# A change to a kernel

A Trainium2 kernel in raw Bass. Each change is traced through the code before it is run; then its result is given, and at the end why.

## The inputs

From the reference program:

~~~python
D_MODEL = 1024
BATCH = 1
SEQ = 256
DEPTH = 1
CHUNK = 64
POOL_GROUPS = 4
POOL_WINDOWS = (2, 4, 8, 16)
POOL_WIDTH = D_MODEL // 2
POOL_GROUP_DIM = POOL_WIDTH // POOL_GROUPS
SB_HEAD_DIM = 64
SB_HEADS = D_MODEL // 128
SB_WIDTH = SB_HEADS * SB_HEAD_DIM
SB_BLOCK = 128
MEM_LEN = 256
X_HEADS = 4
X_HEAD_DIM = D_MODEL // 16
X_WIDTH = X_HEADS * X_HEAD_DIM
N_BRANCHES = 3
D_FF = -(-8 * D_MODEL // (3 * 256)) * 256
RMS_EPS = 1e-6
IN_WIDTH = POOL_WIDTH + 3 * SB_WIDTH + X_WIDTH + N_BRANCHES * D_MODEL
HEAD_DIM = 64
MOBA_HEADS = 8
MOBA_BLOCK = 256
MOBA_TOPK = 3
DSA_HEADS = 8
DSA_MAX_TOPK = 256
IDX_HEADS = 8
IDX_DIM = 64
N_GROUPS = 4
EXPERTS_PER_GROUP = 8
N_EXPERTS = N_GROUPS * EXPERTS_PER_GROUP
EXPERT_TOPK = 2
EXPERT_FF = 512
DISPATCH_BLOCK = 256
Q_CHUNK = 128
ROPE_THETA = 10000.0
NEG = -1e30
MOBA_WIDTH = MOBA_HEADS * HEAD_DIM
DSA_WIDTH = DSA_HEADS * HEAD_DIM
IDX_SCALE = (IDX_HEADS * IDX_DIM) ** -0.5
IN_COLS = sum(IN_SIZES)
def setup_inputs(seed=0):
    out = dict(first_inputs(seed))
    for name, value in second_inputs(seed + 1).items():
        if name != "x":
            out[name + "_2"] = value
    return out
def setup_inputs(seed=0):
    import zlib
    import numpy as np
    out = dict(_drawn_inputs(seed))
    spreads = {}
    factors = {'pool_scale': 2.792,
     'norm_mem': 6.942,
     'norm_ffn_post': 3.063,
     'g_mix_2': 4.26,
     'g_ffn_2': 4.033,
     'b_group_2': 8.0,
     'b_expert_2': 16.01,
     'g_final_2': 8.093}
    for name, (base, spread) in spreads.items():
        noise = np.random.default_rng([zlib.crc32(name.encode()), seed]).standard_normal(out[name].shape)
        drawn = base * np.exp(spread * noise) if base else spread * noise
        out[name] = __import__('jax').numpy.asarray(drawn.astype(out[name].dtype))
    for name, factor in factors.items():
        out[name] = (out[name] * factor).astype(out[name].dtype)
    return out
~~~

## The kernel

This version passes the check below. Parts that the changes do not touch are left out, as marked.

~~~python
import numpy as np
import concourse.bass as bass
from concourse import mybir
F32 = mybir.dt.float32
F32R = mybir.dt.float32r
I32 = mybir.dt.int32
ACT = mybir.ActivationFunctionType
ALU = mybir.AluOpType
AX = mybir.AxisListType
P = 128
T = 256
TB = T // P
D = 1024
KC = D // P
# ... lines 15 to 18 left out
UNIT = 2048
UC = 256
EPS = 1e-6
NEG = -1e30
TAKEN = -3e38
PAD = -2.5e38
TOPK = T // 4
GROUPS, PER_GROUP = 4, 8
# ... lines 27 to 33 stand in the diff
TABLE = {}
_at = 0
for _name, _n in (("ident", P), ("before", P), ("later", P), ("rotate", P), ("keep", CAUSAL), ("hide", CAUSAL),
                  ("cos", 2 * T), ("sin", 2 * T), ("slot", SLOTS), ("rev", EXPERTS), ("revg", GROUPS), ("steps", 8)):
    TABLE[_name] = (_at, _at + _n)
    _at += _n
TABLE_W = _at
def make_table():
# ... lines 42 to 57 left out
    put("hide", np.where(np.concatenate([j <= i, np.ones((P, P), bool), j <= i], 1), 0.0, NEG))
# ... lines 59 to 64 left out
    put("revg", GROUPS - np.arange(GROUPS)[None, :])
# ... lines 66 to 78 left out
def unit_plan(a):
    units = []
    def add(name, w, c0, kc=KC, cols=UC, k0=0, **more):
        src = w[k0 * P:(k0 + kc) * P, c0:c0 + cols].rearrange("(c p) n -> p c n", p=P)
        units.append(dict(name=name, src=[(0, cols, src)], kc=kc, cols=cols, **more))
    kv, w_in = a["w_mem_kv"][0], a["w_in"][0]
    def add_wide(name, w, c0, p=0, **more):
        for j in range(2):
            add(name, w, c0, kc=KC // 2, cols=2 * UC, k0=KC // 2 * j, form="W", j=j, p=p, **more)
    for name, c0, n, f in (("p", 0, 2, "W"), ("q", 512, 2, "B"), ("k", 1024, 2, "B"), ("v", 1536, 2, "W"),
# ... lines 89 to 92 left out
        for j in range(n):
            add(name, w_in, c0 + UC * j, form=f, j=j)
    add("mk", kv, 0, form="B")
    add("mv", kv, UC, form="A")
# ... lines 97 to 99 left out
    for b, j, n in ((0, 0, 2), (0, 2, 2), (2, 0, 4), (1, 0, 2), (1, 2, 2)):
        w, kc, o0 = branches[b]
        add("merge", a[w][0], UC * j, kc=kc, cols=UC * n, form="M", js=range(j, j + n), b=b, o0=o0)
# ... lines 103 to 105 left out
    def add_down(i):
        src = down[i * UC:(i + 1) * UC, :].rearrange("(c p) n -> p c n", p=P)
        units.append(dict(name="down", src=[(0, D, src)], kc=2, cols=D, form="F", i=i))
    for i in range(FF // UC):
        add("g", up, UC * i, form="B", i=i)
        add("u", up, FF + UC * i, form="B", i=i)
# ... lines 112 to 116 left out
    units.append(dict(name="kiwi", kc=KC, cols=136, form="K",
                      src=[(0, DH, src[:, :, 3584:3584 + DH]), (DH, 136, src[:, :, 3584:3656])]))
    for name, c0, f in (("qi", 3072, "B"), ("kb", 2048, "B"), ("qb", 1536, "B"), ("vb", 2560, "W"),
# ... lines 120 to 123 left out
        for j in range(2):
            add(name, w2, c0 + UC * j, form=f, j=j)
    for p in range(4):
        add_wide("gate2", w2, 3656 + 2 * UC * p, p)
    for b, (w, o0) in enumerate((("w_proj_a_2", 0), ("w_proj_b_2", 4))):
        for j in (0, 2):
            add("merge", a[w][0], UC * j, kc=4, cols=2 * UC, form="M", js=range(j, j + 2), b=b, o0=o0)
# ... lines 131 to 234 left out
def layers_kernel(nc, a, table, windows, out):
# ... lines 236 to 264 left out
    gain_rows = [put(f"gain_row{i}", [P, D], F32) for i in range(2)]
# ... lines 266 to 270 left out
    stat = put("stat", [P, 8, 8], F32)
    sq_part = put("sq_part", [P, TB, 4], F32)
# ... lines 273 to 340 left out
    n3g = nc.alloc_sbuf_tensor_at("n3g", [P, TB, KC, P], F32, offset=tab_at + 4 * TABLE["later"][0])
# ... lines 342 to 360 left out
    pick_g = moe("pick_g", [P, TB, GROUPS])
# ... lines 362 to 366 left out
    one_hot = moe("one_hot", [P, TB, P])
# ... lines 368 to 370 left out
    xg = moe("xg", [P, KC, P])
# ... lines 372 to 374 left out
    ps = nc.alloc_psum_tensor("ps", [P, 8, 512], F32)
# ... lines 376 to 403 left out
    even_w, odd_w = ([even_w3[:, :, :] if s is None else slots(s, b) for s, b in zip(at3, (KC, KC, 4))]
                     for at3 in SLOT_OF)
    fourth_w = [extra_w1[:, :, :], extra_w3[:, :, :], even_w[2]]
    third_w = [t[:, :, :].rearrange("p s (c n) -> p (s c) n", c=b // 2) for t, b in zip(third, (KC, KC, 4))]
    def sem(name):
        return nc.alloc_semaphore(name)
# ... lines 410 to 421 left out
    sq_ready, y_half, sq_half = sem("sq_part_ready"), sem("ffn_y_half"), sem("ffn_sq_half")
# ... lines 423 to 432 left out
    sum_hi, n3_ready = sem("merge_hi"), sem("n3_ready")
    piece_done, piece_out = sem("merge_piece_done"), sem("merge_piece_out")
    two_sum, pool_sum, dve_sum = sem("two_branch_sum"), sem("pool_merge_sum"), sem("dve_merge_sum")
    hg_ready, route_T, route_out = sem("hg_ready"), sem("route_T"), sem("route_out")
    vec_T = sem("vec_T")
    sq_done, mean_done, root_done, norm_T = (sem(n) for n in ("sq_done", "mean_done", "rstd_done", "norm_T"))
    pool_w, pool_mixed, pool_p, pool_out = (sem(n) for n in ("pool_w", "pool_mixed", "pool_p", "pool_out"))
    z_done, prep_done, exp_done, mid_ready, mid_done, expo_ready, a_done, right_ready, o_done, pair_out = (
        sem(n) for n in ("z_done", "prep_done", "exp_done", "mid_ready", "mid_done", "expo_ready", "a_done",
                         "right_ready", "o_done", "pair_out"))
# ... lines 443 to 451 left out
    landed_w = [[sem(f"{parity}_w{n}") for n in (1, 3, 2)] for parity in ("even", "odd")]
    first_half = [sem(f"first_half_w{n}") for n in (1, 3, 2)]
    in_fourth = [sem(f"fourth_w{n}_in") for n in (1, 3, 2)]
    in_third3 = [sem(f"third_w{n}_in") for n in (1, 3, 2)]
    route_in, route_exp = sem("route_in"), sem("route_exp")
# ... lines 457 to 463 stand in the diff
    seeded, logit_part = sem("residual_seeded"), sem("logit_part")
    sq_low, gain_high, sq_all = sem("final_sq_low"), sem("final_gain_high"), sem("final_sq_all")
    comb_done = sem("comb_done")
    fin_gain, fin_out = sem("final_gain"), sem("final_out")
    fin_ready = [sem("final_ready0"), sem("final_ready1")]
# ... lines 469 to 473 left out
    def wait_out(eng, u, half=1):
# ... lines 475 to 504 left out
    norm_event, post_event, moe_event, last_event = (0, 1, 3, 5), (2, 4), 6, 7
    out0, out20 = first["out"], first["out2"]
    mean_turn = {event: n + 1 for n, event in enumerate((0, 1, 3, 5, 6, 7))}
# ... lines 508 to 522 left out
    def _(sp):
        def load(u):
            if u >= 3:
                sp.wait_ge(lo_ready, u - 2)
            kc, cols = units[u]["kc"], units[u]["cols"]
            dst = ring[:, u % 3, 0:kc * cols].rearrange("p (c n) -> p c n", c=kc)
            for c0, c1, src in units[u]["src"]:
                sp.dma_start(dst[:, :, c0:c1], src).then_inc(landed[u % 3], 16)
        for tb in range(TB):
            sp.dma_start(h[:, tb, :], a["x"][0, P * tb:P * tb + P, :]).then_inc(in_x[tb], 16)
        for u in range(2):
            dst = ring[:, u, :].rearrange("p (c n) -> p c n", c=KC // 2)
            for half, landing in enumerate((half_in[u], landed[u])):
                part = slice(2 * half, 2 * half + 2)
                sp.dma_start(dst[:, part, :], units[u]["src"][0][2][:, part, :]).then_inc(landing, 16)
# ... lines 538 to 544 left out
        with sp.Fori(2, NF - 1) as i:
            addresses = [sp.snap(i * UC), sp.snap(i * UC + FF), sp.snap(i * 2 - 2)]
            freed = [sp.snap(i * 3 + (S2 - 3 + j - 2)) for j in range(3)]
            for j in range(3):
                s = (S2 + j) % 3
                sp.wait_ge(lo_ready, freed[j])
                if j < 2:
                    dst = ring[:, s, :].rearrange("p (c n) -> p c n", c=KC)
                    src = up_v[:, :, bass.ds(addresses[j], UC)]
                else:
                    dst = ring[:, s, :].rearrange("p (c n) -> p c n", c=2)
                    src = down_v[:, bass.ds(addresses[j], 2), :]
                sp.dma_start(dst, src).then_inc(landed[s], 16)
        w1, w3, w2 = a["w1_2"][0], a["w3_2"][0], a["w2_2"][0]
        sources = (w1.rearrange("e (p c) f -> p e c f", c=KC), w3.rearrange("e (p c) f -> p e c f", c=KC),
                   w2.rearrange("e (p c) n -> p e c n", c=4))
# ... lines 561 to 571 stand in the diff
                half_load(0, 0)
            elif u == second_merge + 2:
                half_load(0, 1)
            elif u == second_merge + 3:
                sp.wait_ge(unit_done, second_merge)
                half_load(1, 0)
            elif u == out20:
                half_load(1, 1)
            load(u)
            if u in (out20, out20 + 1):
                if u == out20:
                    sp.wait_ge(o_done, 28)
                half_load(2, u - out20)
        sp.wait_ge(unit_done, out20)
        expert_load(3, fourth_w, 0, in_fourth[0])
        sp.wait_ge(sum_T, 8)
        expert_load(1, odd_w, 0, landed_w[1][0])
        sp.wait_ge(lo_ready, U - 2)
        expert_load(1, odd_w, 1, landed_w[1][1])
        sp.wait_ge(unit_done, U - 2)
        expert_load(2, third_w, 0, in_third3[0])
        sp.wait_ge(lo_ready, U)
        expert_load(1, odd_w, 2, landed_w[1][2])
        sp.wait_ge(unit_done, U - 1)
        expert_load(2, third_w, 1, in_third3[1])
        sp.wait_ge(unit_done, U)
        expert_load(2, third_w, 2, in_third3[2])
        sp.wait_ge(route_T, 4)
        sp.wait_ge(sq_ready, 4)
# ... lines 601 to 608 stand in the diff
        expert_load(3, fourth_w, 2, in_fourth[2])
        for which in range(3):
            sp.wait_ge((e_w1, e_up, e_y)[which], 2)
            expert_load(5, odd_w, which, landed_w[1][which])
        sp.wait_ge(e_w1, 3)
        expert_load(6, third_w, 0, in_third3[0])
        sp.wait_ge(e_y, 4)
        expert_load(4, even_w, 2, landed_w[0][2])
        for which in (1, 2):
            expert_load(6, third_w, which, in_third3[which])
        for which in range(3):
            sp.wait_ge((e_w1, e_up, e_y)[which], 6)
            expert_load(7, odd_w, which, landed_w[1][which])
        def stream(pass_, lo_pair):
            with sp.Fori(lo_pair, EXPERTS // 2) as i:
                for odd in range(2):
                    e = sp.snap(i * 2 + odd)
                    used = sp.snap(i * 2 + (pass_ * EXPERTS + odd - 1))
                    for which in range(3):
                        sp.wait_ge((e_w1, e_up, e_y)[which], used)
                        expert_load(e, (even_w, odd_w)[odd], which, landed_w[odd][which])
# ... lines 630 to 636 left out
        for tb in range(TB):
# ... lines 638 to 641 left out
    def _(pool):
        nc.gpsimd.memset(minus_half[:, :], -0.5).then_inc(half_ready, 1)
        pool.wait_ge(half_ready, 1)
        def row_load(i, v):
            pool.dma_start(gain_rows[i][:, :], v.partition_broadcast(P)).then_inc(in_gain[i], 16)
        def inverse_root(n):
            pool.wait_ge(mean_done, mean_turn[n])
            nc.gpsimd.tensor_tensor(stat[:, n, 6:8], stat[:, n, 2:4], minus_half[:, :], ALU.pow)\
                .then_inc(root_done, 1)
        def inverse_root_by_block(n):
            event = post_event[n]
            for tb in range(TB):
                pool.wait_ge(post_mean, TB * n + tb + 1)
                nc.gpsimd.tensor_tensor(stat[:, event, 6 + tb:7 + tb], stat[:, event, 2 + tb:3 + tb],
# ... lines 656 to 663 left out
        def add_branch(g, b, j, ended, m):
            total = g[:, 2 * j:2 * j + 2, :].rearrange("p a b -> p (a b)")
            part = g[:, 8 * b + 2 * j:8 * b + 2 * j + 2, :].rearrange("p a b -> p (a b)")
            pool.wait_ge(piece_out, m + 1)
            nc.gpsimd.tensor_tensor(total, total, part, ALU.add).then_inc(ended, 1)
# ... lines 669 to 677 left out
        for c0, n, w, b in ((0, GROUPS, "w_group_2", "b_group_2"), (GROUPS, EXPERTS, "w_expert_2", "b_expert_2")):
# ... lines 679 to 695 left out
    def _(pe):
        mm = nc.tensor.matmul
        def three(dst, l_hi, l_lo, r_hi, r_lo, start, stop):
            mm(dst, l_hi, r_hi, start=start, stop=False)
            mm(dst, l_hi, r_lo, start=False, stop=False)
            return mm(dst, l_lo, r_hi, start=False, stop=stop)
        def unit(u):
            x = units[u]
            kc, cols, s = x["kc"], x["cols"], u % 3
            hi = w_hi[:, s, 0:kc * cols].rearrange("p (c n) -> p c n", c=kc)
            lo = w_lo[:, s, 0:kc * cols].rearrange("p (c n) -> p c n", c=kc)
# ... lines 707 to 779 left out
        def dense(x, bank, hi, lo, part_ready=None):
            kc, cols = x["kc"], x["cols"]
# ... lines 782 to 838 left out
        def row(n):
            pe.wait_ge(root_done, mean_turn[norm_event[n]])
# ... lines 841 to 941 left out
        for step, *arg in plan:
# ... lines 943 to 974 left out
            elif step == "pool_window":
# ... lines 976 to 978 left out
                for g in range(4):
                    dst = ps[:, 6, T * g:T * g + T] if g < 2 else ps[:, 7, T * (g - 2):T * (g - 2) + T]
                    col = slice(P * g, P * g + P)
                    mm(dst, p_tok[:, 0, col], win[:, g, 0:T], start=True, stop=False)
                    last = mm(dst[:, P:T], p_tok[:, 1, col], win[:, g, T:CAUSAL], start=False, stop=True)
                last.then_inc(pool_w, 1)
            elif step == "pool_mix":
# ... lines 986 to 988 left out
                for g in range(4):
                    dst = ps[:, 6, T * g:T * g + T] if g < 2 else ps[:, 7, T * (g - 2):T * (g - 2) + T]
                    last = mm(dst, pool_w_sb[:, g, :], mixed[:, g, :], start=True, stop=True)
# ... lines 992 to 1016 left out
            elif step == "rope":
# ... lines 1018 to 1022 left out
                mm(ps[:, 7, 0:n], const("rotate"), prob_b[r % 2][:, 0:n], start=True, stop=True)\
                    .then_inc(rot_done, 1)
            elif step == "index":
                pe.wait_ge(rope_done, 3)
                for i in (arg[0], arg[0] + 1):
# ... lines 1028 to 1031 left out
                    mm(ps[:, bank, 0:P], q[:, 0:P], kk[:, 0:P], start=True, stop=True)
                    mm(ps[:, bank, P:CAUSAL], q[:, P:T], kk, start=True, stop=True).then_inc(ix_z, 1)
# ... lines 1034 to 1046 left out
        keep_warm(CHOICE_WARM, 5)
        pe.wait_ge(route_sel, 1)
        mm(ps[:, 4, 0:2 * EXPERTS], const("before"), chosen[:, :, :].rearrange("p b e -> p (b e)"), start=True,
           stop=False)
        mm(ps[:, 4, EXPERTS:2 * EXPERTS], ones[:, :], chosen[:, 0, :], start=False, stop=True).then_inc(rank_done, 1)
        mm(ps[:, 7, 0:EXPERTS], ones[:, :], chosen[:, 0, :], start=True, stop=False)
        mm(ps[:, 7, 0:EXPERTS], ones[:, :], chosen[:, 1, :], start=False, stop=True).then_inc(count_done, 1)
        def quad_body(q):
            looped = not isinstance(q, int)
# ... lines 1056 to 1067 stand in the diff
                if looped:
                    arrived = pe.snap(q * 32 + 8 * (e - 2 + e % 2)) if e % 2 == 0 else pe.snap(q * 32 + 8 * (e - 1))
                    return (even_w, odd_w)[e % 2], landed_w[e % 2], arrived
                if q == 0:
                    return ((even_w, odd_w, third_w, fourth_w)[e],
                            (landed_w[0], landed_w[1], in_third3, in_fourth)[e], 16)
                return ((even_w, odd_w, third_w, odd_w)[e],
                        (landed_w[0], landed_w[1], in_third3, landed_w[1])[e], (32, 32, 32, 48)[e])
            def spread_gates():
                pe.wait_ge(hot_ready, q + 1)
                for e in range(QUAD):
                    for tb in range(TB):
                        at_e = T * (e % 2) + P * tb
                        for g in range(4):
                            last = mm(ps[SLOTS * g:SLOTS * g + SLOTS, 4 + e // 2, at_e:at_e + P],
# ... lines 1083 to 1085 left out
            def add_to_tokens(e):
                if e == 0:
                    pe.wait_ge(gt_ready, q + 1)
                    pe.wait_ge(gt_rest, q + 1)
                    if not looped and q == 0:
                        pe.wait_ge(seeded, 4)
                pe.wait_ge(e_yA, pe.snap(e0 + (e + 1)) if looped else e0 + e + 1)
                for tb in range(TB):
                    for g in range(4):
                        part = slice(SLOTS * g, SLOTS * g + SLOTS)
                        last = mm(ps[:, g, T * tb:T * tb + T], gate_T[part, e, P * tb:P * tb + P],
                                  y_part[part, e % 2, :], start=False, stop=True, tile_position=(SLOTS * g, 0),
                                  skip_group_check=True)
                last.then_inc(comb_done, 1)
            for e in range(QUAD):
# ... lines 1101 to 1108 stand in the diff
                            pe.wait_ge((xg_part, xg_ready)[c // 4], q + 1)
                        for g in range(4):
# ... lines 1111 to 1116 stand in the diff
                else:
                    add_to_tokens(e - 1)
                if not looped and q == 0 and e == 0:
                    pe.wait_ge(first_half[2], 16)
                pe.wait_ge(landing[2], arrived)
                pe.wait_ge(e_hidT, done + 1)
                for b in range(4):
                    for g in range(4):
                        last = mm(ps[SLOTS * g:SLOTS * g + SLOTS, 7, 0:UC],
# ... lines 1126 to 1136 left out
    def _(act):
        chain = [0]
        fn = nc.scalar.activation
        def link(ins):
            chain[0] += 1
            ins.then_inc(act_chain, 1)
            act.wait_ge(act_chain, chain[0])
# ... lines 1144 to 1157 left out
        def split_one(u):
            x = units[u]
            n = x["kc"] * x["cols"]
# ... lines 1161 to 1173 left out
        def evacuate(u):
# ... lines 1175 to 1177 left out
            if name in tokens or name in ("gate", "gate2"):
# ... lines 1179 to 1181 left out
                act.wait_ge(root_done, mean_turn[event])
                for tb in range(TB):
# ... lines 1184 to 1186 left out
                    fn(dst, ps[:, banks_of[u][tb], :], ACT.Copy,
                       scale=stat[:, event, 6 + tb:7 + tb]).then_inc(tok_out, 1)
# ... lines 1189 to 1206 left out
        def squares(event, src, ready, junk=junk):
            for tb in range(TB):
                ready(tb)
                ins = fn(junk[:, :], src[:, tb, :], ACT.Square, accum_out=stat[:, event, tb:tb + 1])
# ... lines 1211 to 1216 left out
        def split_half(u, half):
            part = slice(UNIT // 2 * half, UNIT // 2 * half + UNIT // 2)
            act.wait_ge((half_in[u], landed[u])[half], 16)
            fn(w_hi[:, u, part], ring[:, u, part], ACT.Copy).then_inc((hi_half, hi_ready)[half], 1)
# ... lines 1221 to 1255 left out
        for step, *arg in plan:
# ... lines 1257 to 1273 left out
            elif step == "residual":
# ... lines 1275 to 1277 left out
                else:
                    for k in range(2 * TB):
# ... lines 1280 to 1284 left out
                        fn(junk[:, 0:512], ps[:, 4 + k, :], ACT.Square, accum_out=sq_part[:, tb, half:half + 1])\
# ... lines 1286 to 1296 left out
            elif step == "unit":
# ... lines 1298 to 1302 left out
                if units[u]["name"] == "out":
                    half = units[u]["p"]
                    for tb in range(TB if units[u]["j"] else 0):
                        act.wait_ge(*((unit_done, u + 1) if tb else (tok_half, wide_pair[u] + 1)))
                        fn(junk[:, 0:512], ps[:, banks_of[u][tb], :], ACT.Square, accum_out=sq_part[:, tb, half:half + 1])\
                            .then_inc(sq_tok[tb], 1)
                        act.wait_ge(sq_tok[tb], half + 1)
                elif units[u]["name"] == "out2":
                    half = units[u]["p"]
                    for tb in range(TB if units[u]["j"] else 0):
                        part = h[:, tb, 512 * half:512 * half + 512]
                        wait_out(act, u, tb)
                        fn(gain_rows[1][:, 0:512], part, ACT.Square, accum_out=sq_part[:, tb, half:half + 1])\
                            .then_inc(sq_ready, 1)
                        act.wait_ge(sq_ready, 2 * half + tb + 1)
# ... lines 1318 to 1324 left out
            elif step == "sigmoid":
                wait_out(act, (first["merge"], second_merge)[arg[0]] - 1)
                g = (gates, gates2)[arg[0]]
                for b, j in arg[1]:
                    part = g[:, 8 * b + 2 * j:8 * b + 2 * j + 2, :].rearrange("p a b -> p (a b)")
                    fn(part, part, ACT.Sigmoid).then_inc(sig_ready, 1)
# ... lines 1331 to 1352 left out
            elif step == "ffn":
# ... lines 1354 to 1370 left out
                    if j == 0:
                        gate(0, G0 + 1)
                    else:
                        take_low(low_u, 2, G0 + 2, up_low)
                ffn_loop(act, triple)
                split(S2 + 3 * (NF - 1) + 2)
# ... lines 1377 to 1382 stand in the diff
        fn(exp_out[:, :, :].rearrange("p a b -> p (a b)"), exp_in[:, :, :].rearrange("p a b -> p (a b)"), ACT.Exp)\
            .then_inc(route_exp, 1)
        def quad_body(q):
            e0 = act.snap(q * QUAD) if not isinstance(q, int) else 0
            act.wait_ge(xg_half, q + 1)
            fn(xg[:, 0:4, :].rearrange("p a b -> p (a b)"), ps[:, 4, :], ACT.Copy).then_inc(xg_part, 1)
# ... lines 1389 to 1402 left out
        for i in range(2):
            if i:
                act.wait_ge(gain_high, 1)
            for tb in range(TB):
                ins = fn(y_quad[:, 512 * i:512 * i + 512].rearrange("p (a b) -> p a b", a=2),
                         ps[:, 2 * i:2 * i + 2, T * tb:T * tb + T], ACT.Square, accum_out=sq_part[:, tb, i:i + 1])
                link(ins) if tb == 0 else ins.then_inc((sq_low, sq_all)[i], 1)
        act.wait_ge(root_done, mean_turn[last_event])
        act.wait_ge(fin_gain, 1)
        fn(n3[:, 0, :], n3[:, 0, :], ACT.Copy, scale=stat[:, last_event, 6:7]).then_inc(fin_ready[0], 1)
    @block.vector
    def _(dve):
        chain = [0]
        v = nc.vector
        def link(ins):
            chain[0] += 1
            ins.then_inc(dve_chain, 1)
            dve.wait_ge(dve_chain, chain[0])
# ... lines 1421 to 1425 left out
        def split_one(u):
            n = units[u]["kc"] * units[u]["cols"]
            dve.wait_ge(hi_ready, u + 1)
            v.tensor_tensor(w_lo[:, u % 3, 0:n], ring[:, u % 3, 0:n], w_hi[:, u % 3, 0:n].bitcast(F32),
                            ALU.subtract).then_inc(lo_ready, 1)
        def split_ffn(i, j):
# ... lines 1432 to 1436 left out
            v.tensor_tensor(w_lo[:, s, :], ring[:, s, :], w_hi[:, s, :].bitcast(F32), ALU.subtract)\
# ... lines 1438 to 1440 left out
        def mean_square(event):
            v.tensor_scalar(stat[:, event, 2:4], stat[:, event, 0:2], 1.0 / D, EPS, ALU.mult, ALU.add)\
                .then_inc(mean_done, 1)
        def gather_squares(event, n):
            link(v.tensor_reduce(stat[:, event, 0:2], sq_part[:, :, 0:n], AX.X, ALU.add))
            mean_square(event)
            dve.wait_ge(root_done, mean_turn[event])
# ... lines 1448 to 1458 left out
        def first_low(g):
            dve.wait_ge(xh_ready, g + 1)
            for c in (2 * g, 2 * g + 1):
                ins = v.scalar_tensor_tensor(x_lo[:, c, :], ps[:, 2 + g, T * (c % 2):T * (c % 2) + T], vec[:, c:c + 1],
                                             x_hi[:, c, :].bitcast(F32), ALU.mult, ALU.subtract)
            ins.then_inc(x_ready, 1)
        def split_half(u, half):
            part = slice(UNIT // 2 * half, UNIT // 2 * half + UNIT // 2)
            dve.wait_ge((hi_half, hi_ready)[half], u + 1)
            v.tensor_tensor(w_lo[:, u, part], ring[:, u, part], w_hi[:, u, part].bitcast(F32), ALU.subtract)\
# ... lines 1469 to 1476 left out
        def memory_lo(g):
            dve.wait_ge(xh_ready, 4 + g + 1)
            part = slice(2 * g, 2 * g + 2)
            v.tensor_tensor(flat(o_lo[:, part, :]), flat(x_f[:, part, :]), flat(o_hi[:, part, :]).bitcast(F32),
                            ALU.subtract).then_inc(x_ready, 1)
# ... lines 1482 to 1489 left out
        def add_block(n, tb, *gs):
            dve.wait_ge(post_root, TB * n + tb + 1)
            for g in gs:
                cols = slice(UC * g, UC * g + UC)
                v.scalar_tensor_tensor(h[:, tb, cols], y_tok[:, tb, cols], stat[:, post_event[n], 6 + tb:7 + tb],
                                       h[:, tb, cols], ALU.mult, ALU.add).then_inc(h_tok[tb], 1)
# ... lines 1496 to 1503 left out
        def post(n):
# ... lines 1505 to 1509 left out
            else:
                def gained(k):
                    tb, half = divmod(k, 2)
                    cols = slice(512 * half, 512 * half + 512)
# ... lines 1514 to 1553 left out
        def take_middle(k):
            m = ps[:, (6, 2)[k % 2], :]
            dve.wait_ge(mid_done, k + 1)
            if kind(k) == "sb":
                v.tensor_tensor(expo_b[k % 2][:, 0:CAUSAL], expo_b[k % 2][:, 0:CAUSAL], m[:, 0:CAUSAL],
                                ALU.subtract).then_inc(expo_ready, 1)
# ... lines 1560 to 1562 left out
        def take_pair(k):
            if k % 2:
# ... lines 1565 to 1567 left out
                v.tensor_tensor(o_lo[:, c, :], o, o_hi[:, c, :].bitcast(F32), ALU.subtract).then_inc(pair_out, 1)
        def weights(k):
# ... lines 1570 to 1576 left out
            else:
                cut = (0, T, 2 * T) if kd == "x" else (0, P, CAUSAL)
                link(v.reciprocal(softmax[:, 8 * s + 6:8 * s + 8], softmax[:, 8 * s + 2:8 * s + 4]))
                for tb in range(TB):
                    part = prob_b[s][:, cut[tb]:cut[tb + 1]]
# ... lines 1582 to 1588 left out
        def piece(m):
# ... lines 1590 to 1592 left out
            part, total = (flat(g[:, n + 2 * j:n + 2 * j + 2, :]) for n in (8 * b, 0))
            piece_ended(dve, m)
            v.tensor_tensor(part, part, ps[:, m % 2, :], ALU.mult).then_inc(piece_out, 1)
            if b == 1 and j >= 2:
# ... lines 1597 to 1599 left out
                v.tensor_tensor(total, total, part, ALU.add).then_inc(dve_sum, 1)
# ... lines 1601 to 1607 left out
        def rope(r, u):
# ... lines 1609 to 1615 left out
            v.tensor_tensor(dst, expo_b[s][:, 0:n], right_b[s][:, 0:n], ALU.add).then_inc(rope_done, 1)
        def ffn():
            def gate(i, done):
# ... lines 1619 to 1622 left out
                v.tensor_tensor(halves(silu_g[:, :]), ps[:, 0:2, 0:T], halves(low_g[:, :]), ALU.add).then_inc(gate_read, 1)
                dve.wait_ge(gate_read, i + 1)
                v.tensor_tensor(halves(silu_g[:, :]), halves(silu_g[:, :]), row_twice, ALU.mult).then_inc(gate_out, 1)
            def up(i, done):
                dve.wait_ge(unit_done, done)
                dve.wait_ge(up_low, i + 1)
                v.tensor_tensor(halves(act_f[:, :]), ps[:, 2:4, 0:T], halves(low_u[:, :]), ALU.add).then_inc(up_read, 1)
# ... lines 1630 to 1635 left out
            def parts(i):
# ... lines 1637 to 1640 left out
                v.tensor_tensor(lo, act_f[:, :], hi.bitcast(F32), ALU.subtract).then_inc(act_ready, 1)
# ... lines 1642 to 1671 left out
        for step, *arg in plan:
            if step == "norm" and arg[0] == 0:
# ... lines 1674 to 1684 left out
                mean_square(norm_event[0])
            elif step == "memory":
                g = arg[0]
                if g < 0:
# ... lines 1689 to 1691 left out
                    mean_square(norm_event[1])
# ... lines 1693 to 1701 left out
            elif step == "row":
# ... lines 1703 to 1706 left out
                for tb in range(TB):
                    link(v.tensor_scalar(index_w[:, tb, :], ps[:, 3, 8 * tb:8 * tb + 8],
                                         stat[:, norm_event[3], 6 + tb:7 + tb], None, ALU.mult))
# ... lines 1710 to 1713 left out
            elif step == "unit":
# ... lines 1715 to 1727 left out
                if units[u]["name"] == "out" and units[u]["j"]:
# ... lines 1729 to 1731 left out
                    cols = slice(512 * half, 512 * half + 512)
                    for tb in range(TB):
# ... lines 1734 to 1736 left out
                        v.tensor_tensor(y_tok[:, tb, cols], ps[:, banks_of[u][tb], :], gain_rows[0][:, cols], ALU.mult)\
# ... lines 1738 to 1741 left out
                elif units[u]["name"] == "out2" and units[u]["j"]:
                    half = units[u]["p"]
                    if half == 0:
                        dve.wait_ge(in_gain[0], 32)
                    cols = slice(512 * half, 512 * half + 512)
                    for tb in range(TB):
                        dve.wait_ge(*((unit_done, u + 1) if tb else (tok_half, wide_pair[u] + 1)))
# ... lines 1749 to 1760 stand in the diff
            elif step == "pool_mix":
                dve.wait_ge(in_table, 16)
                dve.wait_ge(pool_p, 1)
                for g in range(4):
                    src = ps[:, 6 + g // 2, T * (g % 2):T * (g % 2) + T]
                    gain = vec[:, 16 + g:17 + g]
                    link(v.tensor_scalar(o_hi[:, g, :], src, gain, None, ALU.mult))
                    ins = v.scalar_tensor_tensor(o_lo[:, g, :], src, gain, o_hi[:, g, :].bitcast(F32), ALU.mult,
                                                 ALU.subtract)
                    link(ins) if g < 3 else ins.then_inc(pool_out, 1)
            elif step == "heads":
                if max(sum(arg, [])) < 12:
# ... lines 1773 to 1775 left out
                    for part, ks in ((take_middle, arg[1]), (take_pair, arg[2]), (keep_past, arg[1]),
                                     (weights, arg[0])):
                        for k in ks:
                            part(k)
                else:
                    for part, ks in ((take_pair, arg[2]), (maxima, arg[0]), (weights, arg[0])):
                        for k in ks:
                            part(k)
# ... lines 1784 to 1788 left out
            elif step == "index":
                for i in (arg[0], arg[0] + 1):
                    dve.wait_ge(ix_relu, i + 1)
                    for tb, (c0, c1) in enumerate(columns):
# ... lines 1793 to 1795 left out
                        else:
                            ins = v.scalar_tensor_tensor(score[:, c0:c1], src, w, score[:, c0:c1], ALU.mult, ALU.add)
                        link(ins) if tb == 0 else ins.then_inc(ix_acc, 1)
                    dve.wait_ge(ix_acc, i + 1)
                if arg[0] == 6:
                    link(v.tensor_tensor(work[:, :], score[:, :], const("hide"), ALU.add))
            elif step == "topk":
                for tb, (c0, c1) in enumerate(columns):
                    link(v.max(best8[:, tb, :], work[:, c0:c1]))
                    link(v.match_replace(work[:, c0:c1], best8[:, tb, :], work[:, c0:c1], TAKEN))
            elif step == "select":
                link(v.tensor_scalar(score[:, :], work[:, :], TAKEN / 2, NEG, ALU.is_gt, ALU.mult))
                link(v.tensor_tensor(score[:, :], score[:, :], const("hide"), ALU.add))
        dve.wait_ge(hg_ready, 4)
# ... lines 1810 to 1817 stand in the diff
            link(v.scalar_tensor_tensor(logits[:, tb, :], ps[:, 6 + tb, 0:36], stat[:, moe_event, 6 + tb:7 + tb],
                                        b_route[:, :], ALU.mult, ALU.add))
        def wide(x, n):
            return x.unsqueeze(2).to_broadcast([P, TB, n])
        def tt(dst, a_, b_, op):
            link(v.tensor_tensor(dst, a_, b_, op))
        gmax, place, gsum, _, _, total, share = (r_s[:, i, :] for i in range(7))
        lg, le = logits[:, :, 0:GROUPS], logits[:, :, GROUPS:36]
        link(v.tensor_reduce(gmax, lg, AX.X, ALU.max))
# ... lines 1827 to 1838 stand in the diff
        for tb in range(TB):
            link(v.match_replace(left_e[:, tb, :], top2[:, tb, :], masked_e[:, tb, :], TAKEN))
        v.tensor_scalar(chosen[:, :, :], left_e[:, :, 0:EXPERTS], TAKEN / 2 + PAD / 2, None, ALU.is_lt)\
            .then_inc(route_sel, 1)
        dve.wait_ge(route_sel, 1)
        tt(exp_in[:, :, 0:GROUPS], lg, wide(gmax, GROUPS), ALU.subtract)
        v.tensor_tensor(exp_in[:, :, GROUPS:36], real, wide(best8[:, :, 0], EXPERTS), ALU.subtract)\
            .then_inc(route_in, 1)
        dve.wait_ge(rank_done, 1)
        link(v.scalar_tensor_tensor(flat(rank[:, :, :]), ps[:, 4, 0:2 * EXPERTS], 1.0, flat(chosen[:, :, :]), ALU.add,
                                    ALU.mult))
        def gate_weights():
            dve.wait_ge(route_exp, 1)
            link(v.tensor_reduce(gsum, exp_out[:, :, 0:GROUPS], AX.X, ALU.add))
            link(v.reciprocal(gsum, gsum))
            link(v.tensor_reduce(total, exp_out[:, :, GROUPS:36], AX.X, ALU.add))
            link(v.reciprocal(total, total))
            tt(gate_e[:, :, :], exp_out[:, :, GROUPS:36], wide(total, EXPERTS), ALU.mult)
            tt(gate_e[:, :, :], gate_e[:, :, :], chosen[:, :, :], ALU.mult)
            link(v.tensor_reduce(share, gate_e[:, :, :], AX.X, ALU.add))
            link(v.reciprocal(share, share))
            tt(share, share, gsum, ALU.mult)
            tt(gate_e[:, :, :], gate_e[:, :, :], wide(share, EXPERTS), ALU.mult)
        def count_passes():
            dve.wait_ge(count_done, 1)
            link(v.tensor_reduce(r_s[:, 8, 0:1], ps[:, 7, 0:EXPERTS], AX.X, ALU.max))
            link(v.tensor_scalar(exp_in[:, 0, 0:8], const("steps"), r_s[:, 8, 0:1], None, ALU.is_lt))
            link(v.tensor_reduce(r_s[:, 8, 1:2], exp_in[:, 0, 0:8], AX.X, ALU.add))
            v.tensor_copy(passes_i[:, :], r_s[:, 8, 1:2]).then_inc(passes_ready, 1)
            dve.wait_ge(passes_ready, 1)
        def quad_body(q, i, again=None):
            looped = not isinstance(q, int)
            e0 = dve.snap(q * QUAD) if looped else 0
            at_e = dve.snap(i * QUAD) if looped else i * QUAD
# ... lines 1873 to 1875 left out
            for tb in range(TB):
                mine = rank[:, tb, bass.ds(at_e, QUAD)].unsqueeze(2).to_broadcast([P, QUAD, SLOTS])
                hot = one_hot[:, tb, :].rearrange("p (e s) -> p e s", e=QUAD)
                v.tensor_tensor(hot, slots, mine, ALU.is_equal).then_inc(hot_part, 1)
                dve.wait_ge(hot_part, q * 2 + (tb + 1))
            if not looped:
# ... lines 1882 to 1884 left out
            for tb in range(TB):
                hot = one_hot[:, tb, :].rearrange("p (e s) -> p e s", e=QUAD)
# ... lines 1887 to 1889 left out
            if looped:
# ... lines 1891 to 1894 left out
            for e in range(QUAD):
                done = dve.snap(e0 + (e + 1)) if looped else e + 1
# ... lines 1897 to 1910 left out
        with dve.If(n_pass > 1):
            with dve.Fori(1, n_pass) as again:
                v.tensor_scalar(slot_no[:, :], slot_no[:, :], float(SLOTS), None, ALU.add).then_inc(slot_moved, 1)
# ... lines 1914 to 1918 left out
        for i in (1, 0):
            if i == 0:
                dve.wait_ge(sq_low, 1)
            cols = slice(512 * i, 512 * i + 512)
            for tb in range(TB):
                ins = v.tensor_tensor(n3[:, tb, cols].rearrange("p (a b) -> p a b", a=2),
                                      ps[:, 2 * i:2 * i + 2, T * tb:T * tb + T],
                                      gain_rows[1][:, cols].rearrange("p (a b) -> p a b", a=2), ALU.mult)
# ... lines 1927 to 1929 left out
        link(v.tensor_reduce(stat[:, last_event, 0:2], sq_part[:, :, 0:2], AX.X, ALU.add))
        mean_square(last_event)
        dve.wait_ge(root_done, mean_turn[last_event])
        v.tensor_scalar(n3[:, 1, :], n3[:, 1, :], stat[:, last_event, 7:8], None, ALU.mult).then_inc(fin_ready[1], 1)
# ... lines 1934 to 1954 left out
~~~

## The check

Each version is built for the chip and then run in the instruction-level simulator with its race detector on. The run must end, and the outputs must be finite and agree with the reference within bounds. A version can fail by a data race, a semaphore race, a deadlock, NaN or inf, wrong values, a read of memory that it has not written, or a refusal by the build. The simulator fills memory that was never written with NaN and refuses most reads of bytes that still belong to an earlier tile.

## Change 1, to the kernel above

~~~diff
--- before.py
+++ after.py
@@ -27,7 +27,7 @@
 EXPERTS = GROUPS * PER_GROUP
 EFF = 512
 SLOTS = 32
-CHOICE_WARM = 15
+CHOICE_WARM = 10
 QUAD = 4
 WINDOWS = (2, 4, 8, 16)
 CAUSAL = P + T
@@ -457,7 +457,7 @@
     xg_part, hot_part, slot_moved = sem("xg_part"), sem("hot_part"), sem("slot_moved")
     hot_ready, xg_done, xg_ready, gt_done, gt_ready = (sem(n) for n in ("hot_ready", "xg_done", "xg_ready",
                                                                         "gt_done", "gt_ready"))
-    e_w1 = sem("e_w1")
+    e_w1, e_w1_half = sem("e_w1"), sem("e_w1_half")
     e_up, e_silu, e_hid, e_hidT, e_y, e_yA = (sem(n) for n in (
         "e_up", "e_silu", "e_hid", "e_hidT", "e_y", "e_y_act"))
     gt_rest, xg_half = sem("gt_rest"), sem("xg_half")
@@ -561,11 +561,11 @@
         def expert_load(e, places, which, landing):
             src = sources[which][:, bass.ds(e, 1), :, :].rearrange("p e c n -> p (e c) n")
             sp.dma_start(places[which], src).then_inc(landing, 16)
-        def half_load(which, half):
+        def half_load(which, half, e=0):
             n = (KC, KC, 4)[which] // 2
             part = slice(n * half, n * half + n)
             landing = (first_half, landed_w[0])[half][which]
-            sp.dma_start(even_w[which][:, part, :], sources[which][:, 0, part, :]).then_inc(landing, 16)
+            sp.dma_start(even_w[which][:, part, :], sources[which][:, e, part, :]).then_inc(landing, 16)
         for u in range(S2 + 3 * (NF - 2), U):
             if u == second_merge + 1:
                 sp.wait_ge(o_done, 20)
@@ -601,8 +601,9 @@
         sp.wait_ge(seeded, 4)
         sp.wait_ge(hg_ready, 4)
         expert_load(3, fourth_w, 1, in_fourth[1])
-        sp.wait_ge(e_w1, 1)
-        expert_load(4, even_w, 0, landed_w[0][0])
+        for half in range(2):
+            sp.wait_ge((e_w1_half, e_w1)[half], 1)
+            half_load(0, half, 4)
         sp.wait_ge(e_up, 1)
         expert_load(4, even_w, 1, landed_w[0][1])
         sp.wait_ge(e_y, 1)
@@ -1056,12 +1057,14 @@
             e0 = pe.snap(q * QUAD) if looped else q * QUAD
             if not looped:
                 pe.wait_ge(n3_ready, 2)
-            pe.wait_ge(hot_part, q * 2 + 2)
-            for c in range(KC):
+            for half in range(2):
                 for tb in range(TB):
-                    last = mm(ps[:, 4 + c // 4, P * (c % 4):P * (c % 4) + P], n3g[:, tb, c, :],
-                              one_hot[:, tb, :], start=tb == 0, stop=tb == 1)
-                if c == KC // 2 - 1:
+                    if half == 0:
+                        pe.wait_ge(hot_part, q * 2 + (tb + 1))
+                    for i in range(4):
+                        last = mm(ps[:, 4 + half, P * i:P * i + P], n3g[:, tb, 4 * half + i, :], one_hot[:, tb, :],
+                                  start=tb == 0 and i == 0, stop=tb == 1 and i == 3)
+                if half == 0:
                     last.then_inc(xg_half, 1)
             last.then_inc(xg_done, 1)
             def place_of(e):
@@ -1101,8 +1104,8 @@
                 places, landing, arrived = place_of(e)
                 done = pe.snap(e0 + e) if looped else e0 + e
                 for n in range(2):
-                    if not looped and q == 0 and e == 0:
-                        pe.wait_ge(first_half[n], 16)
+                    if not looped and e == 0 and (q == 0 or n == 0):
+                        pe.wait_ge(first_half[n], 16 * (q + 1))
                     pe.wait_ge(landing[n], arrived)
                     for c in range(KC):
                         if e == 0 and n == 0 and c % 4 == 0:
@@ -1111,6 +1114,8 @@
                             last = mm(ps[SLOTS * g:SLOTS * g + SLOTS, 6, P * n:P * n + P],
                                       xg[:, c, SLOTS * e:SLOTS * e + SLOTS], places[n][:, c, P * g:P * g + P],
                                       start=c == 0, stop=c == KC - 1, tile_position=(0, SLOTS * g))
+                        if not looped and q == 0 and e == 0 and n == 0 and c == KC // 2 - 1:
+                            last.then_inc(e_w1_half, 1)
                     last.then_inc((e_w1, e_up)[n], 1)
                 if e == 0:
                     spread_gates()
@@ -1377,6 +1382,7 @@
                 used = G0 + 3 * NF
         act.wait_ge(root_done, mean_turn[moe_event])
         for tb in range(TB):
+            act.wait_ge(hg_ready, 3 + tb)
             fn(n3g[:, tb, :, :], n3g[:, tb, :, :], ACT.Copy, scale=stat[:, moe_event, 6 + tb:7 + tb])\
                 .then_inc(n3_ready, 1)
         act.wait_ge(route_in, 1)
@@ -1749,12 +1755,20 @@
                         part = h[:, tb, cols]
                         v.tensor_tensor(part, part, ps[:, banks_of[u][tb], :], ALU.add).then_inc(tok_out, 1)
                         wait_out(dve, u, tb)
-                        v.tensor_tensor(n3g[:, tb, :, 64 * half:64 * half + 64].rearrange("t c p -> t p c"),
-                                        part.rearrange("t (p c) -> t p c", c=KC),
-                                        gain_rows[0][:, cols].rearrange("t (p c) -> t p c", c=KC), ALU.mult)\
-                            .then_inc(hg_ready, 1)
+                        def gathered():
+                            v.tensor_tensor(n3g[:, tb, :, 64 * half:64 * half + 64].rearrange("t c p -> t p c"),
+                                            part.rearrange("t (p c) -> t p c", c=KC),
+                                            gain_rows[0][:, cols].rearrange("t (p c) -> t p c", c=KC), ALU.mult)\
+                                .then_inc(hg_ready, 1)
+                        if not half or not tb:
+                            gathered()
                         if half:
                             take_turned(2 + tb)
+                        if half and tb:
+                            dve.wait_ge(sq_ready, 4)
+                            link(v.tensor_reduce(stat[:, moe_event, 0:2], sq_part[:, :, 0:2], AX.X, ALU.add))
+                            mean_square(moe_event)
+                            gathered()
                 elif u == out20 + 2:
                     take_turned(0)
                     take_turned(1)
@@ -1810,8 +1824,7 @@
         v.memset(masked_e[:, :, EXPERTS:], PAD)
         v.memset(top2[:, :, :], PAD)
         link(v.tensor_scalar(slot_no[:, :], const("slot"), 1.0, None, ALU.add))
-        dve.wait_ge(sq_ready, 4)
-        gather_squares(moe_event, 2)
+        dve.wait_ge(root_done, mean_turn[moe_event])
         dve.wait_ge(logit_done, 1)
         dve.wait_ge(in_route, 64)
         for tb in range(TB):
@@ -1827,12 +1840,11 @@
         tt(pick_g[:, :, :], lg, wide(gmax, GROUPS), ALU.is_equal)
         tt(pick_g[:, :, :], pick_g[:, :, :], const("revg").unsqueeze(1).to_broadcast([P, TB, GROUPS]), ALU.mult)
         link(v.tensor_reduce(place, pick_g[:, :, :], AX.X, ALU.max))
-        tt(pick_g[:, :, :], pick_g[:, :, :], wide(place, GROUPS), ALU.is_equal)
-        link(v.tensor_scalar(pick_g[:, :, :], pick_g[:, :, :], 1.0, -NEG, ALU.subtract, ALU.mult))
+        tt(pick_g[:, :, :], pick_g[:, :, :], wide(place, GROUPS), ALU.is_lt)
         own = pick_g[:, :, :].unsqueeze(3).to_broadcast([P, TB, GROUPS, PER_GROUP])
         real = masked_e[:, :, 0:EXPERTS]
-        tt(real.rearrange("p b (g e) -> p b g e", g=GROUPS), le.rearrange("p b (g e) -> p b g e", g=GROUPS), own,
-           ALU.add)
+        link(v.scalar_tensor_tensor(real.rearrange("p b (g e) -> p b g e", g=GROUPS), own, NEG,
+                                    le.rearrange("p b (g e) -> p b g e", g=GROUPS), ALU.mult, ALU.add))
         for tb in range(TB):
             link(v.max(best8[:, tb, :], masked_e[:, tb, 0:EXPERTS]))
         link(v.tensor_copy(top2[:, :, 0:2], best8[:, :, 0:2]))
~~~

### Trace

1. The diff, in order.
 - `CHOICE_WARM` goes from 15 to 10: number of warm-up matmuls on bank 5.
 - New semaphore `e_w1_half`.
 - `half_load` takes an expert `e`.
 - SP: expert 4's w1 load becomes two halves into `even_w[0]`, on `first_half[0]` and `landed_w[0][0]`.
 - PE gather: banks 4 and 5, loop order tb then i, one `start` and one `stop` per bank, `hot_part` waited per block.
 - PE w1: wait on `first_half[n]` also for q = 1, n = 0; increment of `e_w1_half` at c = 3.
 - ACT: `hg_ready` waits before scaling `n3g`.
 - DVE: last `gathered()` moved behind `take_turned(3)`, the `sq_part` reduction and `mean_square`.
 - DVE: `gather_squares(moe_event, 2)` becomes a wait on `root_done`.
 - DVE routing: `is_equal` plus `tensor_scalar` plus add becomes `is_lt` plus `scalar_tensor_tensor`.

2. Warm-up. `keep_warm(CHOICE_WARM, 5)` is followed by `pe.wait_ge(route_sel, 1)`. No printed wait depends on 15. Its body is left out. The next matmuls on bank 5 are PE's own gather with a `start`, so five fewer dummies leave nothing unwritten.

3. Is expert 4's first half written while expert 0 is still read? For q = 0, e = 0, n = 0, the matmuls read `places[0][:, c, ...]`. After c = 3, g = 3, `last.then_inc(e_w1_half, 1)` fires. The Trainium skill's TensorE page states that MATMULs complete in program order, so all reads of chunks 0..3 are over. With KC = 8, n = 4, `half_load(0, 0, 4)` writes slice 0:4 exactly. The second half writes 4:8 after `e_w1` ≥ 1, which sits on the c = 7, g = 3 matmul. The two increments are on different instructions. Closed.

4. Counts. Expert 0 put 16 on `first_half[0]` and 16 on `landed_w[0][0]`. Expert 4 adds 16 to each: 32 and 32. PE at q = 1, e = 0, n = 0 waits `first_half[0]` ≥ 32, then `landed_w[0][0]` ≥ 32, as `place_of` gives. At n = 1 with q = 1 the extra wait is skipped; w3 still comes whole through `expert_load(4, even_w, 1, landed_w[0][1])`. For q = 2, e = 0, looped `arrived` = 64 - 16 = 48, met by expert 8. Each new load is issued only after PE passed the earlier wait on the same semaphore, so two DMAs never share a pending count. Expert 8 needs `e_w1` ≥ 7, by which time expert 4 has been used. Closed.

5. Could SP stall at `e_w1_half`? It was about to wait for `e_w1` ≥ 1 anyway, which is later on PE. PE's first w1 half needs `first_half[0]` ≥ 16, issued far earlier. No cycle.

6. Gather flags. Half 0, bank 4: tb = 0, i = 0 has `start=True`, clearing the bits of the whole 2 KiB bank on all four quadrants (output is 128 partitions). Columns 0:128 are written. i = 1..3 write columns 128:512 with clear bits, so they overwrite. tb = 1, i = 0..3 find set bits and add. With tb outside, a `start` per i at tb = 0 would also have worked only by luck of the order; the single start matches the skill's PSUM idiom for groups sharing a bank. Bank 5 is the same at half 1. `stop` has no data effect. Would a group check object to columns outside the first write? The group is opened in that bank and closed at its last matmul, so no second `start` lands in an open one. The check itself is not shown.

7. Gather waits. DVE increments `hot_part` after each block: values 2q+1, 2q+2. PE waits 2q+1 before reading `one_hot[:, 0]` and 2q+2 before `one_hot[:, 1]`; half 1 follows both. DVE writing block 1 while PE reads block 0 touches disjoint bytes.

8. PE now writes bank 4 one block earlier. Who may still read it? For q = 0, DVE reads `ps[:, 4, 0:2 * EXPERTS]` for `rank` in a `link`, before any `hot_part`. For q ≥ 1, the gate spreads in banks 4 and 5 are evacuated under `gt_ready` and `gt_rest`, both waited at q in `add_to_tokens(0)`, earlier in PE order. ACT's read of bank 4 is covered by `xg_part`, bank 5's by `xg_ready`. Closed.

9. Moved gather, DVE. In unit out20+3 (half 1), tb = 0: `gathered()` gives `hg_ready` 3, then `take_turned(2)`. tb = 1: `take_turned(3)`, wait `sq_ready` ≥ 4, reduce, `mean_square`, `gathered()` gives 4. Does `take_turned(3)` need `hg_ready` 4, making a cycle? Its body and PE's transposes are left out. SP waits `route_T` ≥ 4, `sq_ready` ≥ 4, `seeded` ≥ 4 and `hg_ready` ≥ 4 together before the fourth-expert load; these look like four separate reader groups of `h`. That fits a transpose of `h`, not of `n3g`, where `hg_ready` would be redundant. No printed line makes a cycle.

10. Does `sq_ready` 4 depend on the last gather? ACT does `wait_out(act, u, tb)` and squares `h`; the `tok_out` it needs is incremented by DVE's add before `take_turned(3)`. The printed ACT lines wait for nothing from `gathered()`. `sq_part[:, :, 0:2]` is complete at `sq_ready` 4. The reduction is linked before `mean_square`, so its `stat` read is ordered. Closed on the printed lines.

11. `root_done` no longer implies `n3g` complete. ACT's in-place scale of block tb waits `hg_ready` ≥ 3 + tb. Order of increments: (half 0, tb 0), (half 0, tb 1), (half 1, tb 0), (half 1, tb 1). So 3 completes block 0 and 4 completes block 1. PE's gather waits `n3_ready` ≥ 2. Closed. The closure uses `tb` and `part` immediately, so late binding is harmless.

12. Mean turn. `mean_turn[6]` = 5; the increment still follows event 5's and precedes event 7's. DVE's later wait `root_done` ≥ 5 orders the read of `stat[:, 6, 6:8]`. `in_gain[0]` is unaffected, and the SP load that waits `hg_ready` 4 still follows the last read of `h`.

13. Routing values. `pick_g` is 4-g at maxima, 0 elsewhere; `place` is its maximum. `is_lt` gives 0 for the chosen group, 1 for the rest, ties included. 0·NEG + le = le; 1·NEG + le = -1e30, as (0-1)·1e30 gave before. It stays above PAD = -2.5e38. Same values.

14. Operand shape of `scalar_tensor_tensor`: out, `own` and `le` have three free dims [2, 4, 8]. The skill's DVE scalar-operand page says the two-tensor layout carries three 3-D patterns and no immediate; it does not give this instruction's limit. Could three dims be too many? `pick_g` is contiguous, so `own` folds to (8 step 1, 8 step 0); `le` folds to (2 step 36, 32 step 1); `real` folds to (2, 32). Each therefore fits two free dims if folded separately. Whether the builder folds is not shown; this remains the open build risk. NEG as first scalar with mult then add is an ordinary fp32 immediate, and all operands are SBUF.

15. Weighing. No printed line fails. The riskiest new access is the early DMA over `even_w[0]` chunks 0..3, closed by `last.then_inc(e_w1_half, 1)` with in-order matmul completion. Remaining doubts are the unseen `take_turned` dependence and the instruction's dimension limit. The forecast is a pass.

Verdict before the run: it passes the check (chance of passing: 80 in 100).

### Result

The version passed the check.

## Why change 1 passed

A near version failed with a data race:

~~~text
RaceCondition: Single-core race (core 0)
READ(n3g_119) without proper synchronization with prior op WRITE(n3g_119) which is DVE instruction #621, but this READ is only synchronized with DVE instructions through #620.
Prior Instruction I-6936 : DVE TensorTensor out=[dt.float32@n3g_119_set+1088:[[2048, 128], [1, 64], [128, 8]]] in=[dt.float32@h_54_set+1536:[[2048, 128], [1, 512]], dt.float32@gain_row0_55_set+512:[[1024, 128], [1, 512]]] op=AluOpType.mult  update:S[hg_ready]++1
[cut]
~~~

From that version to this one:

~~~diff
--- before.py
+++ after.py
@@ -1383,4 +1383,5 @@
         act.wait_ge(root_done, mean_turn[moe_event])
         for tb in range(TB):
+            act.wait_ge(hg_ready, 3 + tb)
             fn(n3g[:, tb, :, :], n3g[:, tb, :, :], ACT.Copy, scale=stat[:, moe_event, 6 + tb:7 + tb])\
                 .then_inc(n3_ready, 1)
~~~

The riskiest edit takes the reduction over `sq_part` and `mean_square(moe_event)` out of the later `gather_squares(moe_event, 2)` and puts them before the last `gathered()`. Before, every gather that DVE writes into `n3g` stood ahead of this event's `mean_done` in DVE's order, so ACT's wait on `root_done` covered them all. Now `root_done` can reach `mean_turn[moe_event]` = 5 while the gather of block 1, half 1 is still to come.

ACT then scales `n3g[:, tb, :, :]` in place. `act.wait_ge(hg_ready, 3 + tb)` restores the order. The increments come in the order (half 0, block 0), (half 0, block 1), (half 1, block 0), (half 1, block 1), so 3 completes block 0 and 4 completes block 1.

The near version lacks only that line. Its message names the unprotected write, DVE #621: `n3g` offset 1088 = 1024 + 64 and `h` offset 1536 = 1024 + 512, which is block 1, half 1, with `S[hg_ready]++1`. Its reader is synchronized only through #620, likely the `mean_square` instruction placed just before. The reader is not named; it is likely ACT's scaling `Copy` of block 1.

The rule comes from the code and the message: a semaphore raised before a write does not order a reader after that write.

On a chip. No chip run of this version is shown, and a pass in the simulator leaves that open.

The trace in hindsight. The forecast was right. Step 11 decided it: `root_done` no longer implies the last gather, and the counts 3 and 4 do. Step 6 is false in "would also have worked only by luck of the order": a `start` for each i at tb = 0 clears the bank's bits, so at tb = 1 the columns of i = 0, 1 and 2 would be overwritten and lose block 0's part; only i = 3 would add. The single `start` is needed. Steps 2, 9 and 10 rested on left-out bodies, and step 14 guessed at folding. The pass settles for the build and simulator that `take_turned(3)` makes no cycle, that the group flags are accepted and that the `scalar_tensor_tensor` shape builds.

To carry over. When a statistic is computed before a write that used to precede it, find each reader that relied on the statistic's semaphore for that write, and check that it now waits on something that covers the write, as ACT does here on the write's own semaphore at the count for its block.
